# A change to a kernel

A Trainium2 kernel in raw Bass. Each change is traced through the code before it is run; then its result is given, and at the end why.

## The inputs

From the reference program:

~~~python
D_MODEL = 1024
BATCH = 1
SEQ = 512
DEPTH = 2
N_EVEN = (DEPTH + 1) // 2
N_ODD = DEPTH // 2
MIX_WIDTH = D_MODEL
EPS = 1e-6
HG_DIM = 128
HG_WIDTH = MIX_WIDTH // 2
HG_HEADS = HG_WIDTH // HG_DIM
DA_HEAD_DIM = 64
DA_V_DIM = 2 * DA_HEAD_DIM
DA_WIDTH = MIX_WIDTH - HG_WIDTH
DA_HEADS = DA_WIDTH // DA_V_DIM
DA_QK_WIDTH = DA_HEADS * 2 * DA_HEAD_DIM
Q_BLOCK = 128
GLA_HEADS = 4
GLA_DK = MIX_WIDTH // 2 // GLA_HEADS
GLA_DV = MIX_WIDTH // GLA_HEADS
GLA_GATE_RANK = 16
GLA_TAU = 16.0
CHUNK = 64
N_GROUPS = 4
EXPERTS_PER_GROUP = 4
N_EXPERTS = N_GROUPS * EXPERTS_PER_GROUP
TOP_K = 2
D_EXPERT = D_MODEL // 2
EVEN_SIZES = (HG_WIDTH, HG_WIDTH, HG_WIDTH, HG_WIDTH, DA_QK_WIDTH, DA_QK_WIDTH, DA_WIDTH)
EVEN_IN = 3584
ODD_SIZES = (GLA_HEADS * GLA_DK, GLA_HEADS * GLA_DK, GLA_HEADS * GLA_DV, MIX_WIDTH, GLA_GATE_RANK)
ODD_IN = 3088
kernel_name = 'hybrid_hgrn2_diffattn_gla_hmoe'
~~~

The reference program's inputs, by name, type and shape:

~~~text
x: float32 [1, 512, 1024]
attn_norm: float32 [2, 1024]
ffn_norm: float32 [2, 1024]
even_w_in: float32 [1, 1024, 3584]
even_w_out: float32 [1, 1024, 1024]
hg_lb_logits: float32 [1, 512]
hg_o_norm: float32 [1, 128]
da_q_norm: float32 [1, 64]
da_k_norm: float32 [1, 64]
da_lambda: float32 [1, 4, 64]
da_subln: float32 [1, 128]
odd_w_in: float32 [1, 1024, 3088]
gla_w_alpha: float32 [1, 16, 512]
gla_b_alpha: float32 [1, 512]
gla_o_norm: float32 [1, 256]
odd_w_out: float32 [1, 1024, 1024]
moe_w_group: float32 [2, 1024, 4]
moe_b_group: float32 [2, 4]
moe_w_router: float32 [2, 4, 1024, 4]
moe_b_router: float32 [2, 4, 4]
moe_w_gate: float32 [2, 16, 1024, 512]
moe_w_up: float32 [2, 16, 1024, 512]
moe_w_down: float32 [2, 16, 512, 1024]
~~~

## The kernel

This version passes the check below. Parts that the changes do not touch are left out, as marked.

~~~python
from contextlib import ExitStack
import concourse.bass as bass
from concourse import mybir
F32 = mybir.dt.float32
F32R = mybir.dt.float32r
I32 = mybir.dt.int32
U8 = mybir.dt.uint8
ALU = mybir.AluOpType
ACT = mybir.ActivationFunctionType
AX = mybir.AxisListType.X
P = 128
EPS = 1e-6
NEG = -1e30
class PsumBanks:
# ... lines 15 to 17 left out
        self.last = [None] * 8
        self.uses = {}
    def plan(self, key, banks):
        s = banks[0]
        before = sorted({self.last[b] for b in banks if self.last[b] is not None})
        self.count[s] += 1
        self.uses[key] = (s, self.count[s], before)
        for b in banks:
            self.last[b] = (s, self.count[s])
    def plan_loop(self, key, banks, rounds):
        s = banks[0]
        self.uses[key] = (s, self.count[s] + 1, [])
# ... lines 30 to 32 left out
    def acquire(self, pe, key):
        for s, n in self.uses[key][2]:
            pe.wait_ge(self.free[s], n)
# ... lines 36 to 38 left out
    def wait_full(self, eng, key, i=0):
        s, n, _ = self.uses[key]
        eng.wait_ge(self.full[s], i + n)
    def filled(self, key):
        return self.full[self.uses[key][0]]
    def freed(self, key):
        return self.free[self.uses[key][0]]
class Chain:
    def __init__(self, eng, sem):
        self.eng, self.sem, self.n, self.i, self.per = eng, sem, 0, None, 0
# ... lines 49 to 61 left out
def build(nc, t):
    x_in = t["x"]
    B, T, D = x_in.shape
    NT = T // P
    KD = D // P
    NL = t["attn_norm"].shape[0]
# ... lines 68 to 74 left out
    NE = NG * EPG
    NR = NG + NE
    DE = t["moe_w_gate"].shape[3]
    CAP = 96
# ... lines 79 to 84 stand in the diff
    QSCALE = float(DK) ** -0.5
    DASCALE = float(DA_D) ** -0.5
    GATE_SCALE = 1.0 / 16.0
    LEVELS = 7
# ... lines 89 to 94 left out
    def mixer_steps(l):
        units = [("proj", l, k, u) for k, _ in MIX[l] for u in range(4)]
        halves = {u: [("half", *u[1:]), u] for u in units}
# ... lines 98 to 101 left out
        last = [(k, l, e, p) for p in range(2) for k, e in (("put", LEVELS), ("upd", LEVELS + 1))]
        steps = []
        if l == 0:
            da = [("da", l, i) for i in range(NT * NH + 3)]
            mid = units[4:20]
            for n, unit in enumerate(mid):
                before = mid[n - 1] if n else unit
                stats, dT, fk = [], [], []
                if n and before[2] in ("dq", "dk"):
                    stats, dT = [(k, *before[1:]) for k in ("sum", "stage")], [("dT", *before[1:])]
# ... lines 112 to 156 left out
        wo = [("wo", l, 1, i) for i in range(NT)]
# ... lines 158 to 160 left out
    def norm_steps(n):
        u = [("proj", n // 2, MIX[n // 2][0][0], i) for i in range(NT)]
        halves = [("half", *k[1:]) for k in u]
        x, stat, h, hT = ([(kind, n, i) for i in range(NT)] for kind in ("x", "stat", "h", "hT"))
        own = [("split", n // 2, 0, q) for q in range(4)]
# ... lines 166 to 173 stand in the diff
        def next_group(s):
            g = names.index(s[2]) if s[0] == "proj" else len(names) + s[2]
            return [("split", l, g + 1, q) for q in range(4)] if g < len(names) + 1 else [()] * 4
        for s in steps:
            unit = s[0] in ("proj", "wo")
            if unit and s[3] >= NT - 2:
                q = 2 * (s[3] - NT + 2)
# ... lines 181 to 187 stand in the diff
    with ctx:
        base = nc.sbuf_base
        base += -base % 64
        cursor = [base]
        def at(name, shape, dt, offset):
            return nc.alloc_sbuf_tensor_at(name, shape, dt, offset=offset)
# ... lines 194 to 198 left out
        def sb(name, shape, dt=F32):
            o = cursor[0]
            cursor[0] += size_of(shape, dt)
            return at(name, shape, dt, o)
        def sem(name):
            return ctx.enter_context(nc.semaphore(name))
        x = sb("x_sb", [P, NT, D])
        KB = 1024
        ring = cursor[0]
# ... lines 208 to 213 left out
        ident = sb("ident", [P, P])
# ... lines 215 to 218 left out
        iota_f = sb("iota_free", [P, P])
# ... lines 220 to 243 left out
        xrs = sb("x_rstd", [P, NT])
# ... lines 245 to 251 left out
        arena = cursor[0]
        def ar(name, kb, shape, dt=F32):
            return at(name, shape, dt, arena + kb * KB)
# ... lines 255 to 257 left out
        Q, K, C = ar("Q", 48, [P, NH, T]), ar("K", 56, [P, NH, T]), ar("C", 64, [P, NH, T])
# ... lines 259 to 273 left out
        def wgtT(par):
            return G[:, par, 0:GC]
        def stag(par):
            return G[:, 2 + par, 0:GC]
        xg = ar("xg", 16, [P, D])
# ... lines 279 to 285 stand in the diff
        cursor[0] = arena + 96 * KB
        actT = at("actT", [P, DE // P, CAP], F32, cursor[0])
        actTh = sb("actT_high", [P, DE // P, CAP], F32R)
# ... lines 289 to 294 stand in the diff
        for name, shape in dict(
# ... lines 296 to 302 stand in the diff
        slot = sb("slot", [P, 2, NT], I32)
        assert cursor[0] <= nc.sbuf_usable_end
        w_places = [arena + 48 * KB, ring + 16 * KB, ring, ring + 32 * KB, arena + 32 * KB, arena]
        ew = [at(f"expert_w{j}", [P, KD, GC], F32, o) for j, o in enumerate(w_places)]
        ew_lo = [at(f"expert_w_low{j}", [P, KD, GC], F32R, o) for j, o in enumerate(w_places)]
        PS = ctx.enter_context(nc.psum_tensor("PS", [P, 8, GC], F32))
        hbuf = [nc.dram_tensor(f"h_rows{l}", (T, D), F32).ap() for l in range(NL)]
        ybuf = [nc.dram_tensor(f"y_rows{l}", (NB * CAP, D), F32).ap() for l in range(NL)]
        bk = PsumBanks([sem(f"bank{b}_full") for b in range(8)], [sem(f"bank{b}_free") for b in range(8)])
        x_loaded = [sem(f"x_loaded{i}") for i in range(NT)]
        par1, par2 = sem("params_even_loaded"), sem("params_rest_loaded")
        nw_loaded, on_loaded = sem("norm_weight_loaded"), sem("o_norm_loaded")
        w_loaded = [sem(f"w_loaded{i}") for i in range(2)]
# ... lines 316 to 321 stand in the diff
        consts = sem("consts_ready")
        masks_ready = sem("masks_ready")
        v_step, a_step = sem("vector_step"), sem("scalar_step")
        sq_done, mean_ready, root_ready = sem("sq_done"), sem("mean_square_ready"), sem("root_ready")
        h_ready, hT_a, hT_v = sem("h_ready"), sem("hT_by_scalar"), sem("hT_by_vector")
        x_new = sem("x_updated")
# ... lines 328 to 344 left out
        act_ready, actT_ready, y_ready, y_stored = sem("act_ready"), sem("actT_ready"), sem("y_ready"), sem("y_stored")
        yg_sem = [sem(f"y_gathered{i}") for i in range(2 * NT)]
        stored = sem("out_stored")
        ov_loaded = [sem(f"further_loaded{l}") for l in range(NL)]
        ov_col = [sem(f"further_idxcol{l}") for l in range(NL)]
        ov_gathered = [sem(f"further_gathered{l}") for l in range(NL)]
        ov_pe = [sem(f"further_by_tensor{l}") for l in range(NL)]
        ov_act = [sem(f"further_by_scalar{l}") for l in range(NL)]
        ov_ve = [sem(f"further_by_vector{l}") for l in range(NL)]
        ov_y = [sem(f"further_outputs{l}") for l in range(NL)]
        ov_stored = [sem(f"further_stored{l}") for l in range(NL)]
        ov_oh = [sem(f"further_onehots{l}") for l in range(NL)]
        ov_idx = [sem(f"further_idx{l}") for l in range(NL)]
# ... lines 358 to 365 left out
        for l in range(NL):
            for s in STEPS[l]:
# ... lines 368 to 415 left out
                elif kind == "route":
                    if s[2] == 0:
                        bk.plan(("route", l), [5])
            bk.plan(("rank", l), [4])
# ... lines 420 to 425 stand in the diff
            body(0, 0)
            n0 = link.n if link else 0
# ... lines 428 to 439 left out
        SPLITS = 4
        KS = KD // SPLITS
        GATE, DOWN, UP, LAST = 2, 3, 4, 3 * NE - 1
        def place(l, p0, par):
            return (p0 + 3 * par) % 6
        def wait_loaded(eng, l, p0, b, par):
            r = (p0 + 3 * par) // 6
            eng.wait_ge(ew_loaded[place(l, p0, par)], b * 8 + (16 * (8 * l + r + 1) - 8 * par))
# ... lines 448 to 467 left out
        def _(sp):
# ... lines 469 to 508 left out
            for l in range(NL):
# ... lines 510 to 519 left out
                def load(name, e, dst, done):
                    src = t["moe_w_" + name][l, bass.ds(e, 1)].rearrange("a (k p) n -> p (a k) n", p=P)
                    if name == "down":
                        dst = dst.rearrange("p (k c) n -> p k (c n)", c=2)
# ... lines 524 to 539 left out
                sp.wait_ge(h_stored, 16 * NT * (l + 1))
                bk.wait_full(sp, ("route", l))
# ... lines 542 to 557 left out
                sp.wait_ge(eid_ready, l + 1)
                more = sp.value_load(eid[0:1, 15:16], min_val=0, max_val=NX)
                with sp.If(more > 0):
                    bk.wait_full(sp, ("down", l), NE - 1)
                    with sp.Fori(0, NX) as b:
                        sp.wait_ge(ov_pe[l], b * 4 + 1)
                        sp.sem_inc(group_taken, 1)
# ... lines 565 to 567 left out
                    sp.wait_ge(ov_pe[l], NX * 4 + 1)
                if l + 1 < NL:
                    n = first_group[1]
                    for g, last_use in enumerate((("up", NE - 2), ("gate", NE - 1))):
                        bk.wait_full(sp, (last_use[0], l), last_use[1])
# ... lines 573 to 576 left out
                            load_late_params(1)
                        load_group(n + i, cols(t["odd_w_in"][0], MIX[1][i][1]))
# ... lines 579 to 585 stand in the diff
        def _(pool):
            pool.memset(ident[:], 0.0).then_inc(consts, 1)
# ... lines 588 to 597 left out
            pool.iota(iota_f[:], [[1, P]], base=0, channel_multiplier=0,
                      allow_small_or_imprecise_dtypes=True).then_inc(consts, 1)
            pool.iota(tok_id[:], [[P, NT]], base=0, channel_multiplier=1,
# ... lines 601 to 606 stand in the diff
                pool.sem_inc(gather_issued, 1)
# ... lines 608 to 633 stand in the diff
                    elif s[0] == "out" or s[0] == "da" and s[2] >= 3 and (s[2] - 3) % NH == NH - 1:
                        power(rstd[:, 0:NH])
# ... lines 636 to 638 left out
                pool.indirect_dma_start(xg[0:CAP, :], None, hbuf[l][:], bass.IndirectOffsetOnAxis(idx[:, 0:1], 0)
                                        ).then_inc(gathered, 16)
                with pool.Fori(1, NE) as b:
                    bk.wait_full(pool, ("xgT", l), b - 1)
# ... lines 643 to 659 stand in the diff
            act_ = sc.activation
            etmp_uses = [0]
# ... lines 662 to 665 left out
            def param(dst, src, s):
                sc.dma_start(dst, src, allow_slow_non_contiguous=True).then_inc(s, 16)
# ... lines 668 to 678 left out
            def head_norm(key, dv):
# ... lines 680 to 683 left out
                act_(etmp[:, 0:nbk], z, ACT.Square).then_inc(e_ready, 1)
            load_norm(0)
            for l in range(NL):
                def high(p0, b=0, par=0):
                    wait_loaded(sc, l, p0, b, par)
                    for part in range(SPLITS):
                        w, hi, _ = parts(l, p0, par, part)
                        act_(hi, w, ACT.Copy).then_inc(w_hi, 1)
                for s in STEPS[l]:
# ... lines 693 to 699 left out
                    elif kind == "split":
# ... lines 701 to 703 left out
                            sc.wait_ge(w_half_loaded, 16)
                        else:
# ... lines 706 to 713 stand in the diff
                    elif kind == "alpha":
                        sc.wait_ge(par2, 16 * 3)
                        act_(wah[:], wa[:], ACT.Copy).then_inc(wa_ready, 1)
                    elif kind == "stat":
                        _, n, i = s
# ... lines 719 to 725 stand in the diff
                        cols = slice(i * P, (i + 1) * P)
                        if in_parts(s):
                            for g in range(2):
                                bk.wait_full(sc, (*s, g))
                                act_(hTh[:, 4 * g:4 * g + 4, cols], bank((*s, g)).rearrange("p (k n) -> p k n", k=4),
                                     ACT.Copy).then_inc(hTh_ready, 1)
                        else:
# ... lines 733 to 736 left out
                            sc.sem_inc(bk.freed(key), 1)
                    elif kind == "alpha2":
# ... lines 739 to 741 left out
                        act_(zab[:, 1], zab[:, 1], ACT.Ln, bias=1.0).then_inc(ln_ready, 1)
                    elif kind == "fx":
                        sc.wait_ge(ln_ready, 2)
                        act_(C[:], C[:], ACT.Exp, scale=GATE_SCALE).then_inc(f_ready, 1)
                    elif kind == "proj":
                        _, _, what, u = s
                        bk.wait_full(sc, s)
                        z = bank(s)
                        if what in ("dq", "dk"):
                            take_etmp()
# ... lines 752 to 757 stand in the diff
                                link(act_(Q[:, u], z, ACT.Silu))
                            elif what in ("g", "g2"):
                                c0 = GC if what == "g2" else 0
                                link(act_(G[:, u, c0:c0 + GC], z, ACT.Silu))
# ... lines 762 to 765 left out
                            else:
                                dst, scale = (Q, 1.0) if what == "q" else (K, QSCALE)
                                link(act_(dst[:, u], z, ACT.Copy, scale=scale))
                            sc.sem_inc(QKV_a, 1)
                            sc.sem_inc(bk.freed(s), 1)
                    elif kind == "dT":
                        what, u = s[2:]
                        bk.wait_full(sc, s)
                        dst, w = (dqT, dqw) if what == "dq" else (dkT, dkw)
# ... lines 775 to 777 left out
                        sc.sem_inc(bk.freed(s), 1)
                    elif kind == "inter":
                        for i in range(NT - 1):
                            key = (*s, i)
                            bk.wait_full(sc, key)
                            link(act_(keT[:, i], bank(key), ACT.Copy))
                            sc.sem_inc(keT_ready, 1)
                            sc.sem_inc(bk.freed(key), 1)
                    elif kind == "out":
# ... lines 787 to 793 stand in the diff
                        if i == 0:
                            sc.wait_ge(lam_s, 1)
                            act_(lam[:, 0:2], lam[:, 2:4], ACT.Exp).then_inc(lam_e, 1)
                        j = i - 2
                        if 0 <= j < NT * NH:
# ... lines 799 to 803 left out
                            sc.sem_inc(bk.freed(key), 1)
                        if i < NT * NH:
# ... lines 806 to 814 left out
                            sc.sem_inc(bk.freed(("score", i)), 1)
# ... lines 816 to 819 left out
                act_(rt["eg"][:], rt["eg"][:], ACT.Exp).then_inc(r_eg, 1)
                sc.wait_ge(r_x2, l + 1)
                act_(rt["e2"][:], rt["e2"][:], ACT.Exp).then_inc(r_e2, 1)
                def rows_T(b, par):
                    key = ("xgT", l)
                    bk.wait_full(sc, key, b)
                    act_(xgTh[:, par].rearrange("p (g k) n -> p g (k n)", g=2), PS[:, 4:6, 0:4 * CAP], ACT.Copy).then_inc(xgTh_ready, 1)
                def silu(b):
# ... lines 828 to 832 left out
                    sc.sem_inc(bk.freed(("gate", l)), 1)
                def block_act(b, par):
                    is_int = isinstance(b, int)
                    last = is_int and b == NE - 1
# ... lines 837 to 843 left out
                    if not last:
                        silu(b + 1)
                        high(UP, b, par)
                    if not (is_int and b >= NE - 2):
# ... lines 848 to 865 stand in the diff
                expert_loop(sc, block_act, link)
# ... lines 867 to 873 stand in the diff
                            ins = act_(xgT[:, 4 * g:4 * g + 4], PS[:, 4 + g, 0:4 * CAP].rearrange(
                                "p (k n) -> p k n", k=4), ACT.Copy)
                        ins.then_inc(ov_act[l], 1)
                        sc.wait_ge(ov_pe[l], b * 4 + 3)
                        act_(ex[0:CAP], PS[0:CAP, 0, :], ACT.Silu).then_inc(ov_act[l], 1)
# ... lines 879 to 890 left out
        def _(pe):
# ... lines 892 to 898 left out
            for l in range(NL):
# ... lines 900 to 902 left out
                for s in STEPS[l]:
                    kind = s[0]
                    if kind in ("hT", "oT", "xT"):
                        i = s[2]
                        if kind == "hT":
                            src = h
# ... lines 909 to 915 stand in the diff
                        for g in range(2):
                            k = (*s, g)
                            bk.acquire(pe, k)
# ... lines 919 to 921 left out
                            ins.then_inc(bk.filled(k), 1)
                    elif kind == "alpha":
                        pe.wait_ge(hT_v, tr_no[("hT", 2 * l, NT - 1)])
# ... lines 925 to 930 left out
                        ins.then_inc(bk.filled(s), 1)
                    elif kind == "alpha2":
                        pe.wait_ge(aT_ready, 1)
                        for u in range(4):
                            key = (*s, u)
                            bk.acquire(pe, key)
                            pe.matmul(bank(key), walpha[0:RANK, u * P:(u + 1) * P], aT[0:RANK, :], start=True,
                                      stop=True).then_inc(bk.filled(key), 1)
                    elif kind in ("proj", "half"):
# ... lines 940 to 942 left out
                        if g == n_g:
                            pe.wait_ge(hT_v, tr_no[("hT", 2 * l, u)])
# ... lines 945 to 1060 left out
                    elif kind in ("wo", "wo half"):
# ... lines 1062 to 1073 left out
                        for k in ks:
                            if i == 0 and k % 2 == 0:
                                pe.wait_ge(g_lo_ready, 4 * g + k // 2 + 1)
                            rows = slice(i * P, (i + 1) * P)
# ... lines 1078 to 1098 left out
                M = rt["M"]
# ... lines 1100 to 1124 left out
                def act_T(b):
# ... lines 1126 to 1131 left out
                    ins.then_inc(bk.filled(key), 1)
                def into(name, b, par, p0, b0, par0, midway=None):
# ... lines 1134 to 1136 left out
                    for k in range(KD):
                        if k % KS == 0:
                            wait_low(p0, b0, k // KS)
# ... lines 1140 to 1143 left out
                    ins.then_inc(bk.filled(key), 1)
                def block_pe(b, par):
                    is_int = isinstance(b, int)
                    last = is_int and b == NE - 1
# ... lines 1148 to 1154 left out
                    p0, b0, par0 = (LAST, 0, 0) if last else (DOWN, b, par)
# ... lines 1156 to 1159 left out
                    for k in range(DE // P):
                        wait_low(p0, b0, k)
# ... lines 1162 to 1165 left out
                    ins.then_inc(bk.filled(key), 1)
                    if not last:
                        into("up", b + 1, 1 - par, UP, b, par)
                rows_T(0)
# ... lines 1170 to 1181 stand in the diff
                    ins.then_inc(ov_pe[l], 1)
                    with pe.Fori(0, NX) as b:
# ... lines 1184 to 1201 left out
                        for c in range(2):
                            for k in range(DE // P):
                                ins = pe.matmul(PS[0:CAP, 2 + c, :], actT[:, k], ew[2][:, 2 * k + c, :],
# ... lines 1205 to 1210 stand in the diff
            tt, ts, stt, cp = ve.tensor_tensor, ve.tensor_scalar, ve.scalar_tensor_tensor, ve.tensor_copy
            red = ve.tensor_reduce
            e_uses, n_st, roots = [0], [0], [0]
# ... lines 1214 to 1216 left out
            def rsqrt(dst, sums, n):
                roots[0] += 1
                ts(dst, sums, 1.0 / n, EPS, ALU.mult, ALU.add).then_inc(mean_ready, 1)
                ve.wait_ge(root_ready, roots[0])
            def head_norm(key, dv, outer, dst):
# ... lines 1222 to 1232 left out
                ve.sem_inc(bk.freed(key), 1)
            def constants():
# ... lines 1235 to 1254 left out
                for s in range(LEVELS):
                    link(stt(m2_[:], xx[:], float(1 << s), m1_[:], ALU.is_ge, ALU.mult))
                    link(stt(masks[:, s], xx[:], float(2 << s), m2_[:], ALU.is_lt, ALU.mult))
                link(tt(masks[:, LEVELS], ii[:], jj[:], ALU.is_equal))
                it = iota_f[:, 0:NG]
                link(tt(earlier[:], it.unsqueeze(1).broadcast_to([P, NG, NG]), it.unsqueeze(2).broadcast_to([P, NG, NG]),
# ... lines 1261 to 1266 stand in the diff
                        w, hi, lo = parts(l, pos, 0, part)
                        ve.wait_ge(w_hi, high_count(l, pos, part))
                        tt(lo, w, hi.bitcast(F32), ALU.subtract).then_inc(w_lo_first, 1)
                for s in STEPS[l]:
                    kind = s[0]
                    if kind == "h":
# ... lines 1273 to 1279 left out
                        stt(h[:, i], x[:, i], xrs[:, i:i + 1], normw[:], ALU.mult, ALU.mult).then_inc(h_ready, 1)
                    elif kind == "first" and s[2] == 0:
                        first_low(0, range(SPLITS))
                        ve.wait_ge(rw_loaded, 16 * (NG + 4) * (l + 1))
# ... lines 1284 to 1297 stand in the diff
                        if in_parts(s):
                            for g in range(2):
# ... lines 1300 to 1303 left out
                                ve.sem_inc(bk.freed((*s, g)), 1)
                            ve.sem_inc(hT_v, 1)
                        else:
# ... lines 1307 to 1310 left out
                            ve.sem_inc(bk.freed(key), 1)
# ... lines 1312 to 1318 left out
                    elif kind == "alpha":
# ... lines 1320 to 1325 left out
                        ve.sem_inc(bk.freed(s), 1)
                    elif kind == "alpha2":
                        for u in range(4):
# ... lines 1329 to 1332 left out
                            ve.sem_inc(bk.freed(key), 1)
                            stt(zm, zu, -1.0, zu, ALU.mult, ALU.max).then_inc(z_ready, 1)
# ... lines 1335 to 1429 left out
                    elif kind == "da":
# ... lines 1431 to 1445 left out
                        if 0 <= i < NT * NH:
# ... lines 1447 to 1450 left out
                            p0, p1 = (prob[:, i % 2, c, 0:n] for c in range(2))
# ... lines 1452 to 1457 left out
                    elif kind == "wo":
                        _, _, c, i = s
                        bk.wait_full(ve, s)
                        xs = x[:, i, c * GC:(c + 1) * GC]
# ... lines 1462 to 1501 left out
                ve.sem_inc(bk.freed(key), 1)
                rank, total = r["R"][:, 0:NT], r["R"][:, NT]
# ... lines 1504 to 1515 left out
                ve.sem_inc(bk.freed(key), 1)
                first_low(1, range(2, SPLITS))
                ve.wait_ge(r_eg, l + 1)
                link(red(r["gsum"], r["eg"], AX, ALU.add))
                ve.wait_ge(r_e2, l + 1)
                link(ts(r["den"], r["e2"], 1.0, None, ALU.add))
# ... lines 1522 to 1527 stand in the diff
                link(ve.tensor_tensor_scan(r["off"], ones[:, 0:NE], r["nx"], 0.0, ALU.mult, ALU.add))
                link(tt(r["off"], r["off"], r["nx"], ALU.subtract))
                link(ts(r["q"], rank, float(CAP), None, ALU.is_ge))
# ... lines 1531 to 1535 left out
                link(tt(r["b"], r["b"], r["q"], ALU.add))
                link(tt(r["b"], r["b"], iota_f[:, 0:NE].unsqueeze(1).broadcast_to([P, NT, NE]), ALU.add))
                link(stt(r["j"], r["q"], -float(CAP), rank, ALU.mult, ALU.add))
# ... lines 1539 to 1545 stand in the diff
                nx8 = r["nx"].unsqueeze(1).broadcast_to([P, 16, NE])
                link(tt(r["ein"], it8, off8, ALU.subtract))
                link(tt(r["ein2"], r["ein"], nx8, ALU.is_lt))
                link(stt(r["ein2"], r["ein"], 0.0, r["ein2"], ALU.is_ge, ALU.mult))
                link(tt(r["ein2"], r["ein2"], iota_f[:, 0:NE].unsqueeze(1).broadcast_to([P, 16, NE]), ALU.mult))
                link(red(r["eidf"], r["ein2"], AX, ALU.add))
# ... lines 1552 to 1559 stand in the diff
                def rows_T(b, par):
                    key = ("xgT", l)
                    ve.wait_ge(xgTh_ready, b + (l * NE + 1))
# ... lines 1563 to 1567 left out
                    ve.sem_inc(bk.freed(key), 1)
                def times_up(b):
# ... lines 1570 to 1576 left out
                    ve.sem_inc(bk.freed(("up", l)), 1)
                def block_ve(b, par):
                    is_int = isinstance(b, int)
                    last = is_int and b == NE - 1
# ... lines 1581 to 1587 left out
                    ve.sem_inc(bk.freed(key), 1)
                    if not last:
                        low(UP, b, par)
                    if not (is_int and b >= NE - 2):
# ... lines 1592 to 1600 stand in the diff
                times_up(0)
                expert_loop(ve, block_ve, link)
                more = ve.value_load(eid[0:1, 15:16], min_val=0, max_val=NX)
                with ve.If(more > 0):
                    for k in range(2 * NT):
                        c, i = divmod(k, NT)
                        ts(ohj[:, k], iota_f[:, 0:CAP], r["jc"][:, c, i:i + 1], None, ALU.is_equal).then_inc(ov_oh[l], 1)
                        ts(ohb[:, k], iota_f[:, 0:NBC], r["bc"][:, c, i:i + 1], tok_id[:, i:i + 1],
                           ALU.is_equal, ALU.mult).then_inc(ov_oh[l], 1)
                    ve.wait_ge(ov_pe[l], 1)
                    cp(idx[:], PS[0:CAP, 0, 0:NBC]).then_inc(ov_idx[l], 1)
                    with ve.Fori(0, NX) as b:
# ... lines 1613 to 1625 stand in the diff
def kernel(**inputs):
    import numpy as _np
# ... lines 1628 to 1640 left out
~~~

## The check

Each version is built for the chip and then run in the instruction-level simulator with its race detector on. The run must end, and the outputs must be finite and agree with the reference within bounds. A version can fail by a data race, a semaphore race, a deadlock, NaN or inf, wrong values, a read of memory that it has not written, or a refusal by the build. The simulator fills memory that was never written with NaN and refuses most reads of bytes that still belong to an earlier tile.

## Change 1, to the kernel above

~~~diff
--- before.py
+++ after.py
@@ -79,6 +79,7 @@
     NX = (2 * T - 1) // CAP
     NB = NE + NX
     NBC = 32
+    ZERO_ROW = (NE - 1) * CAP
     FULLS = T // CAP
     GC = 512
     LAM0 = 0.2
@@ -166,8 +167,16 @@
         if n == 0:
             return [stat[0], stat[1], h[0], h[1], hT[0], *own, halves[0], hT[1], stat[2], h[2], u[0], hT[2], stat[3],
                     h[3], u[1], hT[3], u[2], halves[3], u[3]]
-        return [*own, x[0], stat[0], h[0], x[1], hT[0], stat[1], halves[0], h[1], x[2], hT[1], stat[2], u[0],
-                h[2], x[3], hT[2], stat[3], u[1], h[3], hT[3], u[2], halves[3], u[3]]
+        p = [("p", n, i) for i in range(NT)]
+        return [x[0], x[1], own[0], p[0], own[1], stat[0], h[0], own[2], own[3], x[2], hT[0], p[1], stat[1], halves[0],
+                h[1], x[3], hT[1], p[2], stat[2], u[0], h[2], hT[2], p[3], stat[3], u[1], h[3], hT[3], u[2],
+                halves[3], u[3]]
+    added, n = {}, NT
+    for kind, i in (("x", 0), ("x", 1), ("p", 0), ("x", 2), ("p", 1), ("x", 3), ("p", 2), ("p", 3)):
+        n += 2 if kind == "x" else 1
+        added[kind, i] = n
+    def x_count(l, kind, i):
+        return 4 * NT * l + (i + 1 if kind == "wo" else added[kind, i])
     def with_splits(l, steps):
         names = [k for k, _ in MIX[l]]
         out = []
@@ -181,7 +190,6 @@
                 out += [k for k in next_group(s)[q:q + 2] if k]
             out.append(s)
         return out
-    EARLY_ROOTS = (5, 6)
     STEPS = [with_splits(l, norm_steps(2 * l) + mixer_steps(l)) for l in range(NL)]
     NBK = [NH * dv // GC for dv in DVS]
     ctx = ExitStack()
@@ -279,7 +287,9 @@
         xgTh, xgTl = ar("xgT_high", 20, [P, 2, KD, CAP], F32R), ar("xgT_low", 26, [P, 2, KD, CAP], F32R)
         xgT = ar("xgT", 20, [P, KD, CAP])
         whi = ar("weight_high", 64, [P, 2, KD, GC], F32R)
-        yg = ar("yg", 64, [P, 2 * NT, D])
+        yg = [at(f"yg{k}", [P, D], F32, o) for k, o in enumerate(
+            [arena + (48 + 4 * k) * KB for k in range(4)] + [ring + 48 * KB, ring + 52 * KB, arena + 68 * KB, arena + 72 * KB])]
+        y_last = ar("y_last", 64, [P, D])
         yb = at("yb", [P, D], F32, ring + 48 * KB)
         ex = at("ex", [P, DE], F32, ring + 52 * KB)
         act = at("act", [P, DE], F32, ring + 54 * KB)
@@ -289,6 +299,7 @@
         actTl = sb("actT_low", [P, DE // P, CAP], F32R)
         ohj = sb("ohj", [P, 2 * NT, CAP])
         ohb = sb("ohb", [P, 2 * NT, NBC])
+        lastT = sb("last_onehot_T", [CAP, T])
         idx = sb("idx", [CAP, NBC], I32)
         idxcol = sb("idxcol", [CAP, 1], I32)
         rt = {}
@@ -296,7 +307,8 @@
             L=[NT, NR], ge=[NT * (NG + 1), NG, NG], dif=[NT * (NG + 1), NG, NG], cnt=[NT * (NG + 1), NG],
             nth=[2, NT, NG + 1, NG], gmax=[NT], eg=[NT, NG], gsum=[NT], m12=[2, NT], e2=[NT], den=[NT],
             wt=[2, NT], OH=[2, NT, NE], tok=[2, NT, NE], M=[NT + 1, NE], R=[NT + 1, NE], rk=[2, NT], nx=[NE], off=[NE],
-            q=[NT, NE], j=[NT, NE], b=[NT, NE], tA=[2, NT, NE], bc=[2, NT], jc=[2, NT], sl=[2, NT], ein=[16, NE],
+            q=[NT, NE], j=[NT, NE], b=[NT, NE], tA=[2, NT, NE], bc=[2, NT], jc=[2, NT], jz=[2, NT], sl=[2, NT],
+            w_of=[2, NT], w_last=[NT], ein=[16, NE],
             ein2=[16, NE], eidf=[16],
         ).items():
             rt[name] = sb("r_" + name, [P] + shape)
@@ -316,6 +328,8 @@
         g_hi_ready, g_lo_ready, piece_done = sem("group_high_ready"), sem("group_low_ready"), sem("piece_multiplied")
         hTh_ready, wa_ready = sem("hT_high_ready"), sem("w_a_parts_ready")
         rw_scaled = sem("router_scaled")
+        zero_ready, zero_stored = sem("zero_row_ready"), sem("zero_row_stored")
+        last_ready = sem("last_onehot_ready")
         w_half_loaded = sem("first_half_loaded")
         ew_loaded = [sem(f"expert_w_loaded{j}") for j in range(6)]
         rw_loaded = sem("router_loaded")
@@ -420,6 +434,9 @@
             bk.plan(("idx", l), [0])
             for k, b in (("gate", [0]), ("up", [1]), ("down", [2, 3]), ("xgT", [4, 5]), ("actT", [6])):
                 bk.plan_loop((k, l), b, NE)
+            bk.plan(("lastT", l), [7])
+            for i in range(NT):
+                bk.plan(("P", l, i), ([0, 1], [4, 5])[i % 2])
         def bank(key):
             return PS[:, bk.uses[key][0], :]
         def expert_loop(eng, body, link=None):
@@ -579,7 +596,7 @@
                     for c in range(2):
                         load_group(n + len(MIX[1]) + c, cols(t["odd_w_out"][0], c))
             for i in range(NT):
-                sp.wait_ge(x_new, (NL - 1) * 3 * NT + NT + 2 * (i + 1))
+                sp.wait_ge(x_new, x_count(NL - 1, "p", i))
                 sp.dma_start(t["out"][0, i * P:(i + 1) * P, :], x[:, i]).then_inc(stored, 16)
             sp.wait_ge(stored, 16 * NT)
         @block.gpsimd
@@ -601,6 +618,10 @@
                       allow_small_or_imprecise_dtypes=True).then_inc(consts, 1)
             pool.iota(ii[:], [[1, P]], base=0, channel_multiplier=0).then_inc(consts, 1)
             pool.iota(jj[:], [[0, P]], base=0, channel_multiplier=1).then_inc(consts, 1)
+            pool.memset(y_last[0:1, :], 0.0).then_inc(zero_ready, 1)
+            pool.wait_ge(zero_ready, 1)
+            for l in range(NL):
+                pool.dma_start(ybuf[l][ZERO_ROW:ZERO_ROW + 1, :], y_last[0:1, :]).then_inc(zero_stored, 16)
             def gather(l, b, col, n0, done):
                 pool.tensor_copy(idxcol[:], idx[:, bass.ds(b, 1)]).then_inc(col, 1)
                 pool.wait_ge(col, n0)
@@ -608,26 +629,20 @@
                 pool.indirect_dma_start(xg[0:CAP, :], None, hbuf[l][:], bass.IndirectOffsetOnAxis(idxcol[:], 0)
                                         ).then_inc(done, 16)
             roots = [0]
-            def power(dst, n=0):
-                if n == 0:
-                    roots[0] += 1
-                pool.wait_ge(mean_ready, roots[0] + n)
+            def power(dst):
+                roots[0] += 1
+                pool.wait_ge(mean_ready, roots[0])
                 pool.tensor_tensor(dst, dst, neghalf[:, 0:dst.shape[-1]], ALU.pow).then_inc(root_ready, 1)
-            def gather_outputs(l, blocks):
+            def gather_outputs(l, rows):
                 for k in range(2 * NT):
                     i, c = divmod(k, 2)
-                    pool.indirect_dma_start(yg[:, k], None, ybuf[l][0:blocks * CAP], bass.IndirectOffsetOnAxis(
+                    if k == 5:
+                        bk.wait_full(pool, ("actT", l), NE - 1)
+                    pool.indirect_dma_start(yg[k][:], None, ybuf[l][0:rows], bass.IndirectOffsetOnAxis(
                         slot[:, c, i:i + 1], 0)).then_inc(yg_sem[k], 16)
-                    if l + 1 < NL and k in EARLY_ROOTS:
-                        i = EARLY_ROOTS.index(k)
-                        power(xrs[:, i:i + 1], i + 1)
             for l in range(NL):
-                if l:
-                    roots[0] += len(EARLY_ROOTS)
                 for s in STEPS[l]:
-                    if s[0] == "h" and s[1] == 2 and s[2] < len(EARLY_ROOTS):
-                        continue
-                    elif s[0] == "h":
+                    if s[0] == "h":
                         power(xrs[:, s[2]:s[2] + 1])
                     elif s[0] == "sum":
                         power(dstd[:, s[3] % 2])
@@ -643,17 +658,18 @@
                     gather(l, b, idxcol_ready, b + l * (NE - 1), gathered)
                 pool.wait_ge(eid_ready, l + 1)
                 more = pool.value_load(eid[0:1, 15:16], min_val=0, max_val=NX)
+                pool.wait_ge(zero_stored, 16 * NL)
                 with pool.If(more > 0):
-                    pool.wait_ge(y_stored, 16 * NE * (l + 1))
+                    pool.wait_ge(y_stored, 16 * (NE - 1) * (l + 1))
                     pool.wait_ge(ov_idx[l], 1)
                     with pool.Fori(0, NX) as b:
                         pool.wait_ge(ov_pe[l], b * 4 + 1)
                         gather(l, b + NE, ov_col[l], b + 1, ov_gathered[l])
                     pool.wait_ge(ov_act[l], 4 * NX)
-                    gather_outputs(l, NB)
+                    gather_outputs(l, NB * CAP)
                 with pool.If(more < 1):
-                    pool.wait_ge(y_stored, 16 * NE * (l + 1))
-                    gather_outputs(l, NE)
+                    pool.wait_ge(y_stored, 16 * (NE - 1) * (l + 1))
+                    gather_outputs(l, ZERO_ROW + 1)
         @block.scalar
         def _(sc):
             link = Chain(sc, a_step)
@@ -706,8 +722,8 @@
                             sc.wait_ge(w_loaded[g % 2], 16 * (g // 2 + 1))
                         if s[2] == 0 and l and q == 0:
                             bk.wait_full(sc, ("down", l - 1), NE - 2)
-                        if s[2] == 0 and l and q == 2:
-                            sc.wait_ge(y_stored, 16 * NE * l)
+                        if s[2] == 1 and l and q == 0:
+                            sc.wait_ge(x_new, x_count(l - 1, "x", 2))
                         if g and q >= 2:
                             sc.wait_ge(piece_done, 2 * (g - 1) + q - 1)
                         act_(hi, w, ACT.Copy).then_inc(g_hi_ready, 1)
@@ -719,7 +735,7 @@
                         if n == 0:
                             sc.wait_ge(x_loaded[i], 16)
                         else:
-                            sc.wait_ge(x_new, NT + 2 * (i + 1))
+                            sc.wait_ge(x_new, x_count(0, "p", i))
                         row_stat(n, i)
                     elif kind in ("hT", "oT", "xT"):
                         i = s[2]
@@ -752,6 +768,7 @@
                             act_(etmp[:, 0], z, ACT.Square).then_inc(e_ready, 1)
                         else:
                             if what == "f":
+                                sc.wait_ge(zero_stored, 16 * NL)
                                 link(act_(C[:, u], z, ACT.Sigmoid))
                                 link(act_(K[:, u], z, ACT.Sigmoid, scale=-1.0))
                             elif what == "q" and l == 0:
@@ -787,7 +804,7 @@
                         head_norm(s, DVS[l])
                     elif kind == "wo" and s[2] == 1:
                         i = s[3]
-                        sc.wait_ge(x_new, 3 * NT * l + i + 1)
+                        sc.wait_ge(x_new, x_count(l, "wo", i))
                         row_stat(2 * l + 1, i)
                     elif kind == "da":
                         i = s[2]
@@ -848,18 +865,28 @@
                         rows_T(b + 2, par)
                         bk.wait_full(sc, ("down", l), b)
                         high(GATE + 3, b, par)
-                    if is_int and b == NE - 2:
-                        bk.wait_full(sc, ("down", l), b)
-                        high(LAST)
+                    key = ("down", l)
+                    if last:
+                        bk.wait_full(sc, key, b)
+                        for c in range(2):
+                            link(act_(y_last[0:CAP, c * GC:(c + 1) * GC], PS[0:CAP, 2 + c], ACT.Copy))
+                            sc.sem_inc(y_ready, 1)
+                        sc.sem_inc(bk.freed(key), 1)
+                        return
                     if l or not is_int or b:
-                        sc.wait_ge(y_stored, b * 16 + 16 * l * NE)
-                    key = ("down", l)
+                        sc.wait_ge(y_stored, b * 16 + 16 * l * (NE - 1))
                     bk.wait_full(sc, key, b)
                     link(act_(yb[0:CAP].rearrange("p (c n) -> p c n", c=2), PS[0:CAP, 2:4], ACT.Copy))
                     sc.sem_inc(bk.freed(key), 1)
                     sc.dma_start(ybuf[l][bass.ds(b * CAP, CAP), :], yb[0:CAP, :]).then_inc(y_stored, 16)
+                    if is_int and b == NE - 2:
+                        high(LAST)
                 rows_T(0, 0)
                 rows_T(1, 1)
+                key = ("lastT", l)
+                bk.wait_full(sc, key)
+                link(act_(lastT[:], bank(key)[0:CAP], ACT.Copy))
+                sc.sem_inc(bk.freed(key), 1)
                 bk.wait_full(sc, ("gate", l))
                 high(GATE)
                 silu(0)
@@ -867,7 +894,7 @@
                 sc.wait_ge(eid_ready, l + 1)
                 more = sc.value_load(eid[0:1, 15:16], min_val=0, max_val=NX)
                 with sc.If(more > 0):
-                    sc.wait_ge(y_stored, 16 * NE * (l + 1))
+                    sc.wait_ge(y_stored, 16 * (NE - 1) * (l + 1))
                     with sc.Fori(0, NX) as b:
                         sc.wait_ge(ov_pe[l], b * 4 + 2)
                         for g in range(2):
@@ -909,7 +936,7 @@
                             pe.wait_ge(h_ready, NT * s[1] + i + 1)
                         elif kind == "xT":
                             src = x
-                            pe.wait_ge(x_new, 3 * NT * l + i + 1)
+                            pe.wait_ge(x_new, x_count(l, "wo", i))
                         else:
                             src = G
                             pe.wait_ge(o_done, (NT if l == 0 else 2 * NT) + i + 1)
@@ -1170,12 +1197,18 @@
                 pe.wait_ge(xgT_ready, l * NE + 1)
                 into("gate", 0, 0, 0, 0, 0)
                 rows_T(1)
+                key = ("lastT", l)
+                pe.wait_ge(last_ready, l + 1)
+                bk.acquire(pe, key)
+                for i in range(NT):
+                    ins = pe.transpose(bank(key)[0:CAP, i * P:(i + 1) * P], ohj[:, i], ident[:])
+                ins.then_inc(bk.filled(key), 1)
                 into("up", 0, 0, 1, 0, 0)
                 expert_loop(pe, block_pe)
                 pe.wait_ge(eid_ready, l + 1)
                 more = pe.value_load(eid[0:1, 15:16], min_val=0, max_val=NX)
-                pe.wait_ge(bk.freed(("down", l)), bk.uses[("down", l)][1] + NE - 1)
                 with pe.If(more > 0):
+                    pe.wait_ge(bk.freed(("down", l)), bk.uses[("down", l)][1] + NE - 1)
                     pe.wait_ge(ov_oh[l], 4 * NT)
                     for k in range(2 * NT):
                         ins = pe.matmul(PS[0:CAP, 0, 0:NBC], ohj[:, k], ohb[:, k], start=k == 0, stop=k == 2 * NT - 1)
@@ -1205,6 +1238,16 @@
                                                 start=k == 0, stop=k == DE // P - 1)
                         ins.then_inc(ov_pe[l], 1)
                         pe.wait_ge(ov_act[l], b * 4 + 4)
+                pe.wait_ge(bk.freed(("lastT", l)), bk.uses[("lastT", l)][1])
+                for i in range(NT):
+                    key = ("P", l, i)
+                    bk.acquire(pe, key)
+                    for c in range(2):
+                        if i == 0:
+                            pe.wait_ge(y_ready, 2 * l + c + 1)
+                        ins = pe.matmul(PS[:, bk.uses[key][0] + c], lastT[:, i * P:(i + 1) * P],
+                                        y_last[0:CAP, c * GC:(c + 1) * GC], start=True, stop=True)
+                    ins.then_inc(bk.filled(key), 1)
         @block.vector
         def _(ve):
             link = Chain(ve, v_step)
@@ -1261,6 +1304,22 @@
                         ALU.is_lt))
                 for c in range(2):
                     link(ts(nth[:, c], it, float(c + 1 - NG), None, ALU.add))
+            def add_gathered(l, i):
+                for c in range(2):
+                    k = 2 * i + c
+                    ve.wait_ge(yg_sem[k], 16 * (l + 1))
+                    if c:
+                        ve.wait_ge(x_new, x_count(l, "x", i) - 1)
+                    stt(x[:, i], yg[k][:], rt["wt"][:, c, i:i + 1], x[:, i], ALU.mult, ALU.add).then_inc(x_new, 1)
+            def add_last(l, i):
+                key = ("P", l, i)
+                bk.wait_full(ve, key)
+                ve.wait_ge(x_new, x_count(l, "x", i))
+                xs = x[:, i].rearrange("p (c n) -> p c n", c=2)
+                b = bk.uses[key][0]
+                link(stt(xs, PS[:, b:b + 2], rt["w_last"][:, i:i + 1], xs, ALU.mult, ALU.add))
+                ve.sem_inc(x_new, 1)
+                ve.sem_inc(bk.freed(key), 1)
             for l in range(NL):
                 def first_low(pos, which):
                     for part in which:
@@ -1284,14 +1343,9 @@
                         tt(rw[:], rw[:], nwT[:].unsqueeze(2).broadcast_to([P, KD, NR]), ALU.mult).then_inc(rw_scaled, 1)
                         link(ve.memset(rt["M"][:, NT], 0.0))
                     elif kind == "x":
-                        i = s[2]
-                        for c in range(2):
-                            k = 2 * i + c
-                            ve.wait_ge(yg_sem[k], 16)
-                            if c:
-                                ve.wait_ge(x_new, NT + 2 * i + 1)
-                            stt(x[:, i], yg[:, k], rt["wt"][:, c, i:i + 1], x[:, i], ALU.mult, ALU.add
-                                ).then_inc(x_new, 1)
+                        add_gathered(l - 1, s[2])
+                    elif kind == "p":
+                        add_last(l - 1, s[2])
                     elif kind in ("hT", "oT", "xT"):
                         i = s[2]
                         cols = slice(i * P, (i + 1) * P)
@@ -1522,6 +1576,12 @@
                 link(tt(r["den"], r["den"], r["gsum"], ALU.mult))
                 link(ve.reciprocal(r["wt"][:, 0], r["den"]))
                 link(tt(r["wt"][:, 1], r["wt"][:, 0], r["e2"], ALU.mult))
+                link(tt(r["w_of"], r["OH"][:, :, :, NE - 1], r["wt"], ALU.mult))
+                link(tt(r["w_last"], r["w_of"][:, 0], r["w_of"][:, 1], ALU.add))
+                for i in range(NT):
+                    ins = ts(ohj[:, i], iota_f[:, 0:CAP], rank[:, i, NE - 1:NE], r["M"][:, i, NE - 1:NE], ALU.is_equal, ALU.mult)
+                link(ins)
+                ve.sem_inc(last_ready, 1)
                 link(ts(r["nx"], total, float(CAP), None, ALU.is_gt))
                 for m in range(2, FULLS + 1):
                     link(stt(r["nx"], total, float(m * CAP), r["nx"], ALU.is_gt, ALU.add))
@@ -1539,7 +1599,8 @@
                 for of, by in (("bc", "b"), ("jc", "j")):
                     link(tt(r["tA"], r["OH"], r[by].unsqueeze(1).broadcast_to(both), ALU.mult))
                     link(red(r[of], r["tA"], AX, ALU.add))
-                link(stt(r["sl"], r["bc"], float(CAP), r["jc"], ALU.mult, ALU.add))
+                link(stt(r["jz"], r["bc"], float(NE - 1), r["jc"], ALU.not_equal, ALU.mult))
+                link(stt(r["sl"], r["bc"], float(CAP), r["jz"], ALU.mult, ALU.add))
                 link(cp(slot[:], r["sl"]))
                 it8 = iota_f[:, 0:16].unsqueeze(2).broadcast_to([P, 16, NE])
                 off8 = r["off"].unsqueeze(1).broadcast_to([P, 16, NE])
@@ -1552,8 +1613,8 @@
                 link(red(r["eidf"][:, 15:16], r["nx"], AX, ALU.add))
                 link(cp(eid[:], r["eidf"]))
                 ve.sem_inc(eid_ready, 1)
-                def low(p0, b=0, par=0):
-                    for part in range(SPLITS):
+                def low(p0, b=0, par=0, which=range(SPLITS)):
+                    for part in which:
                         w, hi, lo = parts(l, p0, par, part)
                         ve.wait_ge(w_hi, b * (3 * SPLITS) + high_count(l, p0, part))
                         tt(lo, w, hi.bitcast(F32), ALU.subtract).then_inc(w_lo, 1)
@@ -1592,9 +1653,11 @@
                         rows_T(b + 2, par)
                         low(GATE + 3, b, par)
                     if is_int and b == NE - 2:
-                        low(LAST)
+                        low(LAST, which=range(SPLITS - 1))
                     if not last:
                         times_up(b + 1)
+                    if is_int and b == NE - 2:
+                        low(LAST, which=range(SPLITS - 1, SPLITS))
                 rows_T(0, 0)
                 rows_T(1, 1)
                 low(GATE)
@@ -1613,13 +1676,8 @@
                         ve.wait_ge(ov_act[l], b * 4 + 2)
                         ve.wait_ge(ov_pe[l], b * 4 + 3)
                         tt(act[0:CAP], PS[0:CAP, 1, :], ex[0:CAP], ALU.mult).then_inc(ov_ve[l], 1)
-            for i in range(NT):
-                for c in range(2):
-                    k = 2 * i + c
-                    ve.wait_ge(yg_sem[k], 16 * NL)
-                    if c:
-                        ve.wait_ge(x_new, 3 * NT * (NL - 1) + NT + 2 * i + 1)
-                    stt(x[:, i], yg[:, k], rt["wt"][:, c, i:i + 1], x[:, i], ALU.mult, ALU.add).then_inc(x_new, 1)
+            for kind, i in added:
+                (add_gathered if kind == "x" else add_last)(NL - 1, i)
 _INS = ['x', 'attn_norm', 'ffn_norm', 'even_w_in', 'even_w_out', 'hg_lb_logits', 'hg_o_norm', 'da_q_norm',
         'da_k_norm', 'da_lambda', 'da_subln', 'odd_w_in', 'gla_w_alpha', 'gla_b_alpha', 'gla_o_norm', 'odd_w_out',
         'moe_w_group', 'moe_b_group', 'moe_w_router', 'moe_b_router', 'moe_w_gate', 'moe_w_up', 'moe_w_down']
~~~

### Trace

**Step 1. Hunks in order.**
- `ZERO_ROW` = 15·96 = 1440.
- `norm_steps` gains `("p", n, i)` steps and a new order; `x_count` renumbers `x_new`; `EARLY_ROOTS` goes.
- `yg` becomes eight tiles: arena+48..64 KB, ring+48..56 KB, arena+68..76 KB. `y_last` lies at arena+64..68 KB.
- New SBUF: `lastT`, `jz`, `w_of`, `w_last`. New semaphores: `zero_ready`, `zero_stored`, `last_ready`.
- Bank plans: `("lastT", l)` on 7, `("P", l, i)` on [0,1] for even i and [4,5] for odd i.
- SP: output waits use `x_count`.
- Pool: zero row stored to DRAM; plain `power`; gathers wait for 15 stores.
- ACT: split waits, stat waits, the `f` wait, last block into `y_last`, `high(LAST)` moved, `lastT` copied.
- PE: `lastT` transposes; four `P` products at the layer end.
- VE: `add_gathered`, `add_last`, weights, one-hots, `jz`, `low(LAST)` in two pieces.

**Step 2. `x_new` arithmetic.** A layer gives 4 `wo` increments, then `added`: x0→6, x1→8, p0→9, x2→11, p1→12, x3→14, p2→15, p3→16. So a layer makes 16 = 4·NT. In `add_gathered`, c=1 waits for 5, 7, 10 and 13, each one being what its own c=0 produced. `norm_steps` lists x0, x1, p0, x2, p1, x3, p2, p3 in that same order, and the tail loop iterates `added`. SP waits for 25, 28, 31, 32 in layer 1. The counts agree.

**Step 3. Zero row and slots.** Does a choice of expert 15 read something unwritten? `jz` is zero where `bc` = 15, so the slot is 15·96 + 0 = 1440, inside the `ZERO_ROW + 1` rows. Pool writes that row for both layers and waits `zero_stored` ≥ 32 before gathering. Block 15 is no longer stored, so the row stays zero. Overflow blocks start at 1536. The on-chip part is `w_last` times the product; the one-hot is zero for rank ≥ 96, so overflow tokens add nothing there. This closes. Whether another tensor at arena+64 KB is live before `f` is in left-out lines.

**Step 4. `yg` aliases.** Expert positions run gate b+1 = 2+3b, down b = 3+3b, up b+1 = 4+3b. Place 0 (arena+48) last holds position 42, down 13, finished before the 15th store, so k=0..3 are safe. `yb` (k=4) has been stored by then. k=5 covers `ex` and `act` and waits for `actT` 15 to be filled, which also follows up 15 on PE. k=6 and 7 lie in the first half of `weight_high`; if `parts` alternates halves by position, that half last served position 46, up 15. The lines of `parts` are left out. ACT writes `y_last` only after `down` 15 is full.

**Step 5. `lastT`.** VE writes `ohj[:, 0..3]`, links the last, then increments `last_ready`. PE transposes four [128,96] blocks into bank 7, columns 0..511 on 96 partitions: one bank. ACT copies it out after `rows_T(1, 1)`, and PE issues it after `rows_T(1)`; VE passes `last_ready` before its own `rows_T`. No cycle here. The product has K=96 and a [128,512] output per bank, fp32 throughout, and each instruction writes one bank. `add_last` has one PSUM tensor input, [P,2,512], within the rule the Trainium skill gives on its PSUM page.

**Step 6. Block 14 and 15 on ACT and VE.** `high(LAST)` now follows the `yb` store at b=14, still after `down` 14 is full. VE does three parts of `low(LAST)`, `times_up(15)`, then the fourth; ACT's `silu(15)` and `high(LAST)` do not wait for `times_up(15)`. PE's `act_T(15)` needs `times_up(15)`, which needs up 15 and `silu(15)`. This advances. `y_ready` reaches 2 per layer against `2 * l + c + 1`.

**Step 7. Bank reuse by the four products.** `plan` records for each bank `self.last[b] = (s, self.count[s])`, and the next `plan` on it collects these as `before`. P0 uses [0,1], P1 [4,5], P2 [0,1] again, P3 [4,5] again. So P2's `before` holds P0's count on bank 0, and P3's holds P1's count on bank 4. `acquire` does `pe.wait_ge(self.free[s], n)` on them. Who frees? Only `add_last`, with `ve.sem_inc(bk.freed(key), 1)`.

PE's order at the end of layer 0 is `for i in range(NT): ... bk.acquire(pe, key)`, all four before it re-enters `for s in STEPS[l]` with l=1. Hence PE cannot issue any layer-1 transpose until VE has run p0 (for P2) and p1 (for P3).

**Step 8. What does VE do before p1?** Its layer-1 list starts: x0, x1, split 0, p0, split 1, stat0, h0, splits 2 and 3, x2, **hT0**, **p1**. By hand:
- x0 and x1 need gathers 0..3, which Pool issues without waiting on layer 1.
- p0 needs P0 full: PE issued P0 and P1. VE adds, frees bank 0; `x_new` = 9.
- PE takes P2 into [0,1]. At P3 it waits for free[4] to reach P1's count.
- ACT passes stat0 at 9, Pool powers, VE writes h0. x2 needs `yg` 4 and 5, already issued.
- VE reaches hT0. Its branch evacuates PSUM: both arms have `ve.sem_inc(bk.freed(...))`, and `hT_v` gates PE's projections. The exact wait lines there are left out, but the data are PE's `hT` transposes, whose `filled` increment comes from `ins.then_inc(bk.filled(k), 1)` in layer 1's steps.
- PE has not reached them: it stands at P3.

So VE waits at hT0 for PE; PE waits at P3 for p1; p1 stands after hT0 on VE's in-order stream. Could another engine break it? ACT also evacuates hT0; it never frees a `P` key. Pool and SP do not touch bank 4's free semaphore. Could earlier frees already satisfy P3's count? P1's `plan` raised `count[4]` past all `xgT` uses, so P3 needs one more free than those give. Does `with_splits` move steps? The printed part only inserts splits in front of late units. The cycle stands.

**Step 9. Does it happen on every run?** The order of each queue is fixed, and both the overflow and the plain branch reach the same product loop. At the final layer, VE runs p's without hT between them, so that tail is fine, but layer 1 is never entered on PE.

**Step 10. Remaining places.** Pool's `power` now follows plain step order, with one `roots` per `h`; gathers are issued first and do not block it. The group-1 split waits for `x_new` ≥ 11, which x2 reaches before hT0. SBUF growth is about 2.2 KB against an unseen total.

**Step 11. Weighing.** The aliases and counts hold as far as printed. The certain fault on every schedule is the ring PE P3 → VE p1 → VE hT0 → PE hT0 between layers 0 and 1. The forecast is a hang after expert block 15 of layer 0.

Verdict before the run: it deadlocks (chance of passing: 4 in 100).

### Result

The version deadlocked.

~~~text
DeadlockException: Deadlock detected!
simulate(): machine quiescent with 27 timeline(s) still parked — deadlock:
  core 0 I-1924: parked on SemWait { wait: SyncWait { sync_type: semaphore, id: 106, ant_name: Some("bank6_full"), wait_mode: sem_ge_imm, wait_value: Some(54), wait_reg: None }, receive_overhead_ns: 8 }
  core 0 I-386: parked on SemWait { wait: SyncWait { sync_type: semaphore, id: 103, ant_name: Some("bank3_full"), wait_mode: sem_ge_imm, wait_value: Some(11), wait_reg: None }, receive_overhead_ns: 0 }
  core 0 I-5292: parked on SemWait { wait: SyncWait { sync_type: semaphore, id: 112, ant_name: Some("bank4_free"), wait_mode: sem_ge_imm, wait_value: Some(38), wait_reg: None }, receive_overhead_ns: 29 }
  core 0 I-771: parked on SemWait { wait: SyncWait { sync_type: semaphore, id: 148, ant_name: Some("mean_square_ready"), wait_mode: sem_ge_imm, wait_value: Some(26), wait_reg: None }, receive_overhead_ns: 35 }
[cut]
~~~

## Trying a fix

Step 8 found this fault. The third printed line is its PE wait at P3, `bank4_free` at 38; `bank6_full` at 54 is likely ACT in hT0. P2 holds banks 0 and 1, so a projection on them could likely block likewise: all `p` steps go before `hT[0]`.

~~~diff
--- before.py
+++ after.py
@@ -169,6 +169,6 @@
                     h[3], u[1], hT[3], u[2], halves[3], u[3]]
         p = [("p", n, i) for i in range(NT)]
-        return [x[0], x[1], own[0], p[0], own[1], stat[0], h[0], own[2], own[3], x[2], hT[0], p[1], stat[1], halves[0],
-                h[1], x[3], hT[1], p[2], stat[2], u[0], h[2], hT[2], p[3], stat[3], u[1], h[3], hT[3], u[2],
+        return [x[0], x[1], own[0], p[0], own[1], x[2], p[1], x[3], p[2], p[3], stat[0], h[0], own[2], own[3], hT[0],
+                stat[1], halves[0], h[1], hT[1], stat[2], u[0], h[2], hT[2], stat[3], u[1], h[3], hT[3], u[2],
                 halves[3], u[3]]
     added, n = {}, NT
~~~

VE now frees P0 to P3 before it needs any layer-1 transpose, so PE can leave the product loop and no later bank use can wait for a `p` behind it. The order of `x` and `p` still equals `added`, so every `x_count` holds, and the order of the other steps on PE and ACT is unchanged. No space is added. The risk is a race or wrong value in the aliases of layer 1, which the hang hid and which rest partly on left-out lines. Chance of passing: 70 in 100.

The patched version passed the check.

The run confirms that the ring is gone, and shows no race or wrong value in layer 1; the patched version was not run on a chip. The patch cures the fault but may add more order than needed: moving `x[3]`, `p[2]` and `p[3]` rests on a guess at left-out projection banks, and no run tested `p[1]` alone. It gives up the overlap of those adds with layer 1's first transposes and projections. The on-chip last block stays, and no other printed place shows the slip.

## Why change 1 failed

A wait for a bank's free can pass only if the step that gives the free comes, on its own engine, before any step that needs the waiting engine's later work. The rule comes from the code's semaphore arithmetic and each engine's program order. In the passing kernel before the change PE had no such products at a layer's end.

A chip would hang too: the Trainium skill's page on debugging hangs names unsatisfiable semaphore waits as a cause.

The trace in hindsight. Steps 7 and 8 decided it, and both hold. The recounted `x_new` values hold as well: 9, 12, 15 and 16 for p0 to p3 in layer 0, and 25, 28, 31 and 32 at SP.

Step 8 rested on left-out wait lines of the hT branch. The parked `bank4_free` wait, and the pass once every `p` step stood before `hT[0]`, support it. The failing run stopped before the `yg` aliases of step 4 and the zero row of step 3 were fully exercised. The patched version keeps both and passed, under its own order of steps and on the check's inputs. Step 4's reading of `parts` still rests on left-out lines. Its formula down b = 3+3b is false for block 15, whose down weights stand at `LAST` = 47, in place 5. Its conclusion about place 0 does not change, since position 42 is still the last one there.

To carry over. When an engine waits for a bank to be freed, check that the step freeing the earlier use stands, in the freeing engine's order, before any step that needs the waiting engine's later work.
